# A change to a kernel

A Trainium2 kernel in Tile. Each change is traced through the code before it is run; then its result is given, and at the end why.

## The inputs

From the reference program:

~~~python
D_MODEL = 1024
BATCH = 1
SEQ = 256
DEPTH = 1
HEAD_DIM = 64
NSA_HEADS = 4
NSA_W = NSA_HEADS * HEAD_DIM
NSA_CMP_LEN = 32
NSA_CMP_STRIDE = 16
NSA_CMP_HIDDEN = 256
NSA_SEL_BLOCK = 64
NSA_TOPN = 16
NSA_WINDOW = 512
MOBA_HEADS = 4
MOBA_W = MOBA_HEADS * HEAD_DIM
MOBA_BLOCK = 256
MOBA_TOPK = 3
CONV_CH = 256
CONV_WIDTH = 31
HGRN_HEADS = 4
HGRN_KDIM = 64
HGRN_VDIM = 64
HGRN_W = HGRN_HEADS * HGRN_VDIM
HGRN_CHUNK = 64
MIX_WIDTH = NSA_W + MOBA_W + CONV_CH + HGRN_W
IN_WIDTHS = (NSA_W, HEAD_DIM, HEAD_DIM, HEAD_DIM, HEAD_DIM, HEAD_DIM, HEAD_DIM, 3 * NSA_HEADS,
             MOBA_W, MOBA_W, MOBA_W, 2 * CONV_CH, HGRN_W, HGRN_W, HGRN_W, HGRN_W)
IN_COLS = NSA_W + 6 * HEAD_DIM + 3 * NSA_HEADS + 3 * MOBA_W + 2 * CONV_CH + 4 * HGRN_W
D_FF = 4 * D_MODEL
REL_BUCKETS = 32
REL_MAX_EXACT = 16
REL_MAX_DIST = 128
N_ATTN_HEADS = NSA_HEADS + MOBA_HEADS
Q_BLOCK = 128
LN_EPS = 1e-5
RMS_EPS = 1e-6
BIG = 1e9
DEEPNORM_ALPHA = (2 * DEPTH) ** 0.25
~~~

The reference program's inputs, by name, type and shape:

~~~text
x: float32 [1, 256, 1024]
w_in: float32 [1, 1024, 2956]
nsa_cmp_pe: float32 [1, 2, 32, 64]
nsa_cmp_w1: float32 [1, 2, 2048, 256]
nsa_cmp_b1: float32 [1, 2, 256]
nsa_cmp_w2: float32 [1, 2, 256, 64]
conv_dw_w: float32 [1, 31, 256]
conv_dw_b: float32 [1, 256]
conv_ln_g: float32 [1, 256]
conv_ln_b: float32 [1, 256]
conv_pw_w: float32 [1, 256, 256]
hgrn_lb_logits: float32 [1, 256]
hgrn_norm_g: float32 [1, 256]
w_out: float32 [1, 1024, 1024]
ln1_g: float32 [1, 1024]
ln1_b: float32 [1, 1024]
w_ff1: float32 [1, 1024, 4096]
w_ff2: float32 [1, 4096, 1024]
ln2_g: float32 [1, 1024]
ln2_b: float32 [1, 1024]
rel_bias: float32 [8, 32]
~~~

## The kernel

This version passes the check below.

~~~python
from contextlib import ExitStack
import numpy as np
import concourse.bass as bass
import concourse.tile as tile
from concourse import mybir
from concourse._compat import with_exitstack
F32 = mybir.dt.float32
F32R = mybir.dt.float32r
U32 = mybir.dt.uint32
AF = mybir.ActivationFunctionType
ALU = mybir.AluOpType
PSUM = bass.MemoryType.PSUM
DRAM = bass.MemoryType.DRAM
P = 128
S = 256
D = 1024
KT = D // P
D_FF = 4096
NC_CMP = 15
LEVELS = (32, 16, 8, 4, 2, 1)
ALPHA = 2.0 ** 0.25
LN_EPS = 1e-5
RMS_EPS = 1e-6
BIG = 3.0e38
C_ID, C_MEAN, C_BLK, C_HOT, C_LEV = 0, 128, 256, 384, 768
C_END = C_LEV + 64 * len(LEVELS)
R_DW, R_DB, R_CG, R_CB, R_HG, R_G1, R_B1, R_PE, R_BC = 0, 62, 64, 66, 68, 70, 78, 86, 118
R_END = 122
def shape_constants():
    c = np.zeros((P, C_END), np.float32)
    c[:, C_ID:C_ID + P] = np.eye(P)
    c[:, C_MEAN:C_MEAN + P] = 1.0 / 256.0
    for a in (0, 64):
        c[a:a + 64, C_BLK + a:C_BLK + a + 64] = 1.0 / 64.0
    d = np.arange(383) - 127
    n = np.maximum(d, 1)
    large = 16 + (np.log(n / 16.0) / np.log(8.0) * 16 + 1e-9).astype(np.int64)
    bucket = np.where(d < 16, np.maximum(d, 0), np.minimum(large, 31))
    bucket = np.where(d < 0, 32, bucket)
    c[bucket, C_HOT + np.arange(383)] = -1.0
    s = np.arange(P)[:, None]
    for i, b in enumerate(LEVELS):
        up = np.arange(P).reshape(-1, 2, b)[:, 1].reshape(1, -1)
        ok = (s // (2 * b) == up // (2 * b)) & (s % (2 * b) < b)
        c[:, C_LEV + 64 * i:C_LEV + 64 * (i + 1)] = ok
    return c
@with_exitstack
def layer(ctx, tc, I, const, out):
    nc = tc.nc
    V, A, T, G = nc.vector, nc.scalar, nc.tensor, nc.gpsimd
    cst = ctx.enter_context(tc.tile_pool(name="cst", bufs=1))
    raws = ctx.enter_context(tc.tile_pool(name="raws", bufs=5))
    his = ctx.enter_context(tc.tile_pool(name="his", bufs=3))
    los = ctx.enter_context(tc.tile_pool(name="los", bufs=3))
    wk = ctx.enter_context(tc.tile_pool(name="wk", bufs=1))
    dr = ctx.enter_context(tc.tile_pool(name="dr", bufs=1, space=DRAM))
    ps = ctx.enter_context(tc.tile_pool(name="ps", bufs=1, space=PSUM))
    def at_(rank):
        tc.cur_priority = int(rank * 10000)
    BUFS = dict(h=8, c=3, a=6)
    def t2_(tag, name, dt=F32):
        return wk.tile([P, 2, S], dt, name=name, tag=tag, bufs=BUFS[tag])
    def log_sigmoid(dst, z):
        A.activation(dst, z, AF.Abs)
        A.activation(dst, dst, AF.Exp, scale=-1.0)
        A.activation(dst, dst, AF.Ln, bias=1.0)
        V.scalar_tensor_tensor(dst, z, 0.0, dst, op0=ALU.min, op1=ALU.subtract)
    def bank(tag, shape, bufs):
        return ps.tile(shape, F32, name=tag, tag=tag, bufs=bufs)
    def mmbank():
        return bank("mm", [P, 2, S], 2)
    def tbank(shape):
        return bank("tt", shape, 2)
    def hbank(shape):
        return bank("hg", shape, 2)
    def abank(shape):
        return bank("acc", shape, 2)
    x = I["x"][0]
    def load_x(tiles, halves):
        for c in range(0, D, D // halves):
            for t in range(2):
                nc.sync.dma_start(tiles[t][:, c:c + D // halves], x[P * t:P * t + P, c:c + D // halves])
        return tiles
    cc = cst.tile([P, C_END], F32, name="cc")
    xn = load_x([wk.tile([P, D], F32, name="xn", tag="t4", bufs=3) for _ in range(2)], 2)
    nc.scalar.dma_start(cc[:, :C_MEAN], const[:, :C_MEAN])
    nc.gpsimd.dma_start(cc[:, C_MEAN:], const[:, C_MEAN:])
    A.preload_act_table_set("natural_log_exp_and_others")
    ident = cc[:, C_ID:C_ID + P]
    mean_m = cc[:, C_MEAN:C_MEAN + P]
    blk_m = cc[:, C_BLK:C_BLK + P]
    rows = cst.tile([P, P], F32, name="rows")
    for r0, n, name in ((R_DW, 62, "conv_dw_w"), (R_DB, 2, "conv_dw_b"), (R_CG, 2, "conv_ln_g"),
                        (R_CB, 2, "conv_ln_b"), (R_HG, 2, "hgrn_norm_g"), (R_G1, 8, "ln1_g"),
                        (R_B1, 8, "ln1_b"), (R_PE, 32, "nsa_cmp_pe"), (R_BC, 4, "nsa_cmp_b1")):
        ap = I[name]
        G.dma_start(rows[r0:r0 + n, :], bass.AP(tensor=ap.tensor, offset=ap.offset, ap=[[P, n], [1, P]]))
    relb = cst.tile([8, 32], F32, name="relb")
    G.dma_start(relb, I["rel_bias"])
    class Weight:
        def __init__(self, rank, shape, pieces, step):
            at_(rank)
            a, b = shape
            self.raw = raws.tile([P, 2048], F32, name="raw")[:, :a * b].rearrange("p (a b) -> p a b", a=a)
            for i, j, k, l, src in pieces:
                nc.sync.dma_start(self.raw[:, i:j, k:l], src)
            self.h = his.tile([P, 2048], F32R, name="hi")[:, :a * b].rearrange("p (a b) -> p a b", a=a)
            self.l = los.tile([P, 2048], F32R, name="lo")[:, :a * b].rearrange("p (a b) -> p a b", a=a)
            for i in range(0, a, step):
                j = min(a, i + step)
                A.activation(self.h[:, i:j], self.raw[:, i:j], AF.Copy)
                V.tensor_tensor(self.l[:, i:j], self.raw[:, i:j], self.h[:, i:j].bitcast(F32), op=ALU.subtract)
    def w_cols(rank, w, *ranges, step=4):
        w = w.rearrange("(k p) n -> p k n", p=P)
        pieces, o = [], 0
        for a, b in ranges:
            pieces += [(k, k + step, o, o + b - a, w[:, k:k + step, a:b]) for k in range(0, KT, step)]
            o += b - a
        return Weight(rank, (KT, o), pieces, step)
    def w_rows(rank, w, r0, n):
        w = w[r0:r0 + n * P, :].rearrange("(k p) n -> p k n", p=P)
        return Weight(rank, (n, w.shape[2]), [(0, n, 0, w.shape[2], w)], 1)
    chunk_no = iter(range(100))
    def in_cols(*ranges, step=4):
        c = next(chunk_no)
        w = w_cols(R_SPLIT + c, I["w_in"][0], *ranges, step=step)
        w.rank = R_PROJ + c
        return w
    R_SPLIT, R_EVAC, R_HGRN, R_CONV, R_CMP, R_NSA, R_MOBA, R_PROJ, R_TAPS, R_WO = (
        100, 150, 200, 210, 215, 220, 230, 300, 400, 500)
    R_NORM, R_ACT, R_FSPLIT, R_FF = 600, 640, 650, 700
    xh = wk.tile([P, KT, S], F32R, name="xh", tag="xh")
    xl = wk.tile([P, KT, S], F32R, name="xl", tag="xl")
    for k in range(0, KT, 2):
        pt = (tbank if k % 4 else hbank)([P, 2, S])
        for i in range(2):
            for t in range(2):
                T.transpose(pt[:, i, P * t:P * t + P], xn[t][:, P * (k + i):P * (k + i) + P], ident)
        A.activation(xh[:, k:k + 2], pt, AF.Copy)
        V.tensor_tensor(xl[:, k:k + 2], pt, xh[:, k:k + 2].bitcast(F32), op=ALU.subtract)
    def proj_t(w, tiles=2):
        at_(w.rank)
        dst = mmbank()
        for i in range(tiles):
            for k in range(KT):
                h, l = w.h[:, k, P * i:P * i + P], w.l[:, k, P * i:P * i + P]
                T.matmul(dst[:, i], h, xh[:, k], start=(k == 0), stop=False)
                T.matmul(dst[:, i], h, xl[:, k], start=False, stop=False)
                T.matmul(dst[:, i], l, xh[:, k], start=False, stop=(k == KT - 1))
        at_(R_EVAC)
        return dst
    def proj_n(w):
        at_(w.rank)
        n = w.h.shape[2]
        dst = mmbank()
        for t in range(2):
            for k in range(KT):
                h, l = xh[:, k, P * t:P * t + P], xl[:, k, P * t:P * t + P]
                T.matmul(dst[:, t, :n], h, w.h[:, k], start=(k == 0), stop=False)
                T.matmul(dst[:, t, :n], h, w.l[:, k], start=False, stop=False)
                T.matmul(dst[:, t, :n], l, w.h[:, k], start=False, stop=(k == KT - 1))
        at_(R_EVAC)
        return dst
    def evac(tag, name, src, scale=1.0):
        dst = t2_(tag, name)
        A.activation(dst, src, AF.Copy, scale=scale)
        return dst
    mixh = wk.tile([P, KT, S], F32R, name="mixh")
    mixl = wk.tile([P, KT, S], F32R, name="mixl")
    def mixed(k, src):
        pairs = [(mixh[:, 2 * k:2 * k + 2], mixl[:, 2 * k:2 * k + 2], src)] if not isinstance(src, list) else [
            (mixh[:, 2 * k + p], mixl[:, 2 * k + p], src[p]) for p in range(2)]
        for h, l, v in pairs:
            A.activation(h, v, AF.Copy)
            V.tensor_tensor(l, v, h.bitcast(F32), op=ALU.subtract)
    flat = lambda t: t.rearrange("p a s -> p (a s)")
    at_(R_HGRN)
    pr = hbank([P, R_END])
    T.transpose(pr, rows[:R_END, :], ident[:R_END, :R_END])
    cols = cst.tile([P, R_END], F32, name="cols")
    V.tensor_copy(cols, pr)
    eps_rms = cst.tile([P, 1], F32, name="eps_rms")
    G.memset(eps_rms, RMS_EPS)
    eps_ln = cst.tile([P, 1], F32, name="eps_ln")
    G.memset(eps_ln, LN_EPS)
    def half_tiles(r):
        return [(t, p, slice(64 * r, 64 * r + 64)) for t in range(2) for p in range(2)]
    cg_w = in_cols((1676, 1932), step=2)
    ca_w = in_cols((1420, 1676))
    at_(R_CONV)
    hc = wk.tile([P, 2, 30 + S], F32, name="hc")
    G.memset(hc[:, :, :30], 0.0)
    pcg = proj_t(cg_w)
    tg = t2_("c", "tg")
    log_sigmoid(tg, pcg)
    A.activation(tg, tg, AF.Exp)
    pca = proj_t(ca_w)
    V.tensor_tensor(hc[:, :, 30:], tg, pca, op=ALU.mult)
    at_(R_TAPS)
    yc = t2_("c", "yc")
    for k in range(31):
        for i in range(2):
            w = cols[:, R_DW + 2 * k + i:R_DW + 2 * k + i + 1]
            if k == 0:
                V.tensor_scalar(yc[:, i], hc[:, i, k:k + S], w, cols[:, R_DB + i:R_DB + i + 1],
                                op0=ALU.mult, op1=ALU.add)
            else:
                V.scalar_tensor_tensor(yc[:, i], hc[:, i, k:k + S], w, yc[:, i], op0=ALU.mult, op1=ALU.add)
    at_(R_HGRN + 2)
    relT = cst.tile([33, 8], F32, name="relT")
    pb = hbank([32, 8])
    T.transpose(pb, relb, ident[:8, :8])
    V.memset(relT[32:33, :], -BIG)
    V.tensor_copy(relT[:32, :], pb)
    pb2 = hbank([8, 384])
    T.matmul(pb2, relT, cc[:33, C_HOT:C_HOT + 384], start=True, stop=True)
    relv = cst.tile([8, 384], F32, name="relv")
    V.tensor_copy(relv, pb2)
    rel_d = dr.tile([8, 384], F32, name="rel_d")
    G.dma_start(rel_d, relv)
    toep = cst.tile([P, 8, S], F32, name="toep", tag="gb", bufs=1)
    G.dma_start(toep, bass.AP(tensor=rel_d.tensor, offset=rel_d.offset, ap=[[1, P], [384, 8], [1, S]]))
    def neg_bias(h0, nh, first, step, n):
        a = toep[:, h0, S - 1 - first:]
        dims = [list(a.ap[0])] + ([[2 * S, nh]] if nh > 1 else []) + [[-step, n]]
        return bass.AP(tensor=a.tensor, offset=a.offset, ap=dims)
    n1_w = in_cols((256, 448), (512, 576))
    n2_w = in_cols((448, 512), (576, 652))
    pk = proj_t(n1_w)
    kvc = wk.tile([P, S], F32, name="kvc")
    kk = [wk.tile([P, S], F32, name=f"kk{i}") for i in range(2)]
    ksw = [wk.tile([P, S], F32, name=f"ksw{i}") for i in range(2)]
    A.activation(kvc, pk[:, 0], AF.Copy)
    V.tensor_copy(ksw[0], pk[:, 1])
    for i in range(2):
        G.memset(kk[i][:, S - 1:], 0.0)
        G.dma_start(kk[i][:64, :], kvc[64 * i:64 * i + 64, :])
        G.dma_start(kk[i][64:, :S - 1], kvc[64 * i:64 * i + 64, 1:])
    G.dma_start(ksw[1][:64, :], ksw[0][64:, :])
    G.dma_start(ksw[1][64:, :], ksw[0][:64, :])
    qn_w = in_cols((0, 256))
    pn = proj_n(n2_w)
    vn = wk.tile([P, 2, 140], F32, name="vn")
    A.activation(vn, pn[:, :, :140], AF.Copy)
    at_(R_NSA)
    gate = wk.tile([P, 2, 4, 3], F32, name="gate")
    gflat = gate.rearrange("p t h f -> p t (h f)")
    log_sigmoid(gflat, vn[:, :, 128:140])
    A.activation(gate, gate, AF.Exp)
    def scores(qT, kT, hb):
        res = []
        for t in range(2):
            n = P * (t + 1)
            pr_ = wk.tile([P, 4, n], F32, name=f"p{t}", tag="t4" if t else "a", bufs=3 if t else BUFS["a"])
            mx = wk.tile([P, 4], F32, name=f"mx{t}", tag=f"mx{t}", bufs=2)
            sm = wk.tile([P, 4], F32, name=f"sm{t}", tag=f"sm{t}", bufs=2)
            for r in range(2):
                pp = tbank([P, 2, n])
                q = slice(64 * r, 64 * r + 64)
                for h in (r, r + 2):
                    T.matmul(pp[:, h // 2], qT[q, h // 2, P * t:P * t + P], kT(h)[q, :n], start=True, stop=True)
                for h in (r, r + 2):
                    V.tensor_tensor_reduce(out=pr_[:, h], in0=pp[:, h // 2], in1=neg_bias(hb + h, 1, S - n, 1, n),
                                           op0=ALU.add, op1=ALU.min, scale=1.0, scalar=BIG, accum_out=mx[:, h:h + 1])
            for h in range(4):
                A.activation(pr_[:, h], pr_[:, h], AF.Exp, scale=-1.0, bias=mx[:, h:h + 1], accum_out=sm[:, h:h + 1])
            res.append((pr_, sm))
        return res
    def weigh(res, g):
        for t in range(2):
            pr_, sm = res[t]
            V.reciprocal(sm, sm)
            if g is not None:
                V.tensor_tensor(sm, sm, gate[:, t, :, g], op=ALU.mult)
            for h in range(4):
                A.activation(pr_[:, h], pr_[:, h], AF.Copy, scale=sm[:, h:h + 1])
    def p_trans(res):
        p0 = wk.tile([P, 4, S], F32, name="pt0", tag="t4", bufs=3)
        p1 = wk.tile([P, 4, P], F32, name="pt1", tag="a", bufs=BUFS["a"])
        for dst, t, s in ((p0[:, :, :P], 0, 0), (p0[:, :, P:], 1, 0), (p1, 1, 1)):
            pt_ = tbank([P, 4, P])
            for h in range(4):
                T.transpose(pt_[:, h], res[t][0][:, h, P * s:P * s + P], ident)
            A.activation(dst, pt_, AF.Copy)
        return p0, p1
    def pv(po, pts, vv, first, last):
        p0, p1 = pts
        for p in range(2):
            for r in range(2):
                h = 2 * p + r
                o = po[p][64 * r:64 * r + 64]
                T.matmul(o, vv(0, h), p0[:, h], start=first, stop=False)
                T.matmul(o[:, P:], vv(1, h), p1[:, h], start=False, stop=last)
    qn = evac("a", "qn", proj_t(qn_w), -0.125)
    f_w = in_cols((2188, 2444))
    q_w = in_cols((1932, 2188))
    pz = proj_t(f_w)
    at_(R_HGRN)
    logf = t2_("h", "logf")
    log_sigmoid(logf, pz)
    kf = t2_("h", "kf")
    V.tensor_tensor(kf, logf, pz, op=ALU.subtract)
    A.activation(kf, kf, AF.Exp)
    scan_m = cst.tile([P, 2 * S], F32, name="scan_m")
    G.memset(scan_m, 1.0)
    G.memset(scan_m.rearrange("p (a b) -> p a b", b=64)[:, :, 0:1], 0.0)
    cum = t2_("h", "cum")
    V.tensor_tensor_scan(flat(cum), scan_m, flat(logf), 0.0, op0=ALU.mult, op1=ALU.add)
    i_w = in_cols((2444, 2700))
    qf = evac("h", "qf", proj_t(q_w))
    g_w = in_cols((2700, 2956))
    iv = evac("h", "iv", proj_n(i_w))
    at_(R_CMP)
    blk = [wk.tile([P, 16, 32], F32, name=f"blk{i}", tag="c", bufs=BUFS["c"]) for i in range(2)]
    for i in range(2):
        G.memset(blk[i], 0.0)
        src = bass.AP(tensor=kk[i].tensor, offset=kk[i].offset, ap=[list(kk[i].ap[0]), [2, 16], [16, NC_CMP]])
        pe = cols[:, R_PE + 16 * i:R_PE + 16 * i + 16]
        V.tensor_tensor(blk[i][:, :, :NC_CMP], src, pe[:, :, None].to_broadcast([P, 16, NC_CMP]), op=ALU.add)
    w1 = I["nsa_cmp_w1"][0]
    ph = abank([P, S])
    for c in range(2):
        chunk = []
        for i in range(2):
            raw = raws.tile([P, 2048], F32, name="raw").rearrange("p (a b) -> p a b", a=8)
            nc.sync.dma_start(raw, w1[i, 1024 * c:1024 * c + 1024, :].rearrange("(k p) n -> p k n", p=P))
            chunk.append(raw)
        for j in range(8):
            for i in range(2):
                a = 64 * i + 32 * (j % 2)
                T.matmul(ph[a:a + 32, :], blk[i][:, 8 * c + j, :], chunk[i][:, j, :],
                         start=(c == 0 and j < 2), stop=(c == 1 and j >= 6))
    w2 = cst.tile([P, 2, 2, 64], F32, name="w2")
    G.dma_start(w2, I["nsa_cmp_w2"][0].rearrange("i (k p) n -> p i k n", p=P))
    w2k = cst.tile([P, 2, 2, 64], F32, name="w2k")
    for r in range(2):
        G.tensor_copy(w2k[:, :, r, :], w2[:, 0])
    hid = wk.tile([P, S], F32, name="hid", tag="s1", bufs=2)
    A.activation(hid, ph, AF.Copy)
    pht = abank([P, 2, 2, 32])
    selr = cst.tile([P, 2, 32], F32, name="selr")
    for i in range(2):
        V.tensor_tensor(selr[:, i], ident[:, 64 * i:64 * i + 32], ident[:, 64 * i + 32:64 * i + 64], op=ALU.add)
    for c in range(2):
        T.matmul(pht[:, c], hid[:, P * c:P * c + P], selr, start=True, stop=True)
    u = wk.tile([P, 2, 2, 32], F32, name="u")
    b1 = cols[:, R_BC:R_BC + 4].rearrange("p (i c) -> p c i", i=2)
    V.tensor_tensor(u, pht, b1[:, :, :, None].to_broadcast([P, 2, 2, 32]), op=ALU.add)
    u2 = wk.tile([P, 2, 2, 32], F32, name="u2")
    u3 = wk.tile([P, 2, 2, 32], F32, name="u3")
    c0 = 2.0 * float(np.sqrt(2.0 / np.pi))
    V.tensor_tensor(u2, u, u, op=ALU.mult)
    V.tensor_scalar(u2, u2, 0.044715 * c0, c0, op0=ALU.mult, op1=ALU.add)
    V.tensor_tensor(u2, u2, u, op=ALU.mult)
    log_sigmoid(u3, u2)
    A.activation(u3, u3, AF.Exp)
    V.tensor_tensor(u3, u3, u, op=ALU.mult)
    hv4 = wk.tile([P, 2, 4, 32], F32, name="hv4")
    V.tensor_copy(hv4, u3[:, :, 1][:, :, None].to_broadcast([P, 2, 4, 32]))
    pkc = abank([P, 2, 64])
    for c in range(2):
        T.matmul(pkc[:, 0, :32], w2k[:, c].rearrange("p r n -> p (r n)"), u3[:, c, 0, :], start=(c == 0), stop=(c == 1))
    for c in range(2):
        T.matmul(pkc[:, 1], hv4[:, c].rearrange("p r n -> p (r n)"), w2[:, 1, c], start=(c == 0), stop=(c == 1))
    kcT = wk.tile([P, 32], F32, name="kcT")
    V.tensor_copy(kcT, pkc[:, 0, :32])
    vc4 = wk.tile([P, 64], F32, name="vc4")
    V.tensor_copy(vc4, pkc[:, 1])
    at = wk.tile([P, 2, 4, P], F32, name="at")
    a01 = t2_("h", "a01").rearrange("p a (b s) -> p (a b) s", b=2)
    def lev_split(t, b):
        v = flat(t).rearrange("p (n u b) -> p n u b", u=2, b=b)
        return v[:, :, 0], v[:, :, 1]
    def hgrn_exp(b):
        dd = t2_("h", "dd")
        lo, up = lev_split(cum, b)
        dlo, dup = lev_split(dd, b)
        ref = lo[:, :, b - 1:b].to_broadcast(list(lo.shape))
        V.tensor_tensor(dlo, ref, lo, op=ALU.subtract)
        if b == 64:
            V.tensor_copy(dup, up)
        else:
            V.tensor_tensor(dup, up, ref, op=ALU.subtract)
        return dd
    def hgrn_qk(dd, b):
        A.activation(dd, dd, AF.Exp)
        qk = t2_("h", "qk")
        for o, e, a in zip(lev_split(qk, b), lev_split(dd, b), (lev_split(kf, b)[0], lev_split(qf, b)[1])):
            V.tensor_tensor(o, e, a, op=ALU.mult)
        return qk
    for r in range(2):
        pd = hbank([P, 4, P])
        for i, (t, p, q) in enumerate(half_tiles(r)):
            T.matmul(pd[:, i], qf[q, p, P * t:P * t + P], kf[q, p, P * t:P * t + P], start=True, stop=True)
        V.tensor_tensor(at[:, r], pd, ident[:, None, :].to_broadcast([P, 4, P]), op=ALU.mult)
    for li, b in enumerate(LEVELS):
        qk = hgrn_qk(hgrn_exp(b), b)
        up = lev_split(qk, b)[1].rearrange("p (a n) b -> p a n b", a=2)
        nb = 64 // b
        msk = cc[:, C_LEV + 64 * li:C_LEV + 64 * (li + 1)].bitcast(U32).rearrange("p (n b) -> p n b", b=b)
        for r in range(2):
            pl = hbank([P, 4, 64])
            for i, (t, p, q) in enumerate(half_tiles(r)):
                T.matmul(pl[:, i], qk[q, p, P * t:P * t + P], up[q, p, nb * t:nb * t + nb], start=True, stop=True)
            dst = at[:, r].rearrange("p a (n u b) -> p a n u b", u=2, b=b)[:, :, :, 1]
            V.copy_predicated(dst, msk[:, None].to_broadcast([P, 4, nb, b]), pl.rearrange("p a (n b) -> p a n b", b=b))
    dd = hgrn_exp(64)
    last = lambda c: cum[:, :, 64 * c + 63:64 * c + 64].to_broadcast([P, 2, 64])
    cblk = lambda t, c: t[:, :, 64 * c:64 * c + 64]
    de = t2_("h", "de")
    V.tensor_tensor(cblk(de, 0), cblk(dd, 0), last(1), op=ALU.add)
    V.tensor_tensor(cblk(de, 1), last(1), cblk(cum, 1), op=ALU.subtract)
    V.tensor_copy(cblk(de, 2), cblk(cum, 2))
    V.tensor_tensor(cblk(de, 3), cblk(cum, 3), last(2), op=ALU.add)
    qk = hgrn_qk(dd, 64)
    for r in range(2):
        pl = hbank([64, 4, 64])
        for i, (t, p, q) in enumerate(half_tiles(r)):
            T.matmul(pl[:, i], qk[q, p, P * t:P * t + 64], qk[q, p, P * t + 64:P * t + P], start=True, stop=True)
        A.activation(at[:64, r, :, 64:], pl, AF.Copy)
    A.activation(de, de, AF.Exp)
    qk = t2_("h", "qk")
    V.tensor_tensor(qk[:, :, :P], de[:, :, :P], kf[:, :, :P], op=ALU.mult)
    V.tensor_tensor(qk[:, :, P:], de[:, :, P:], qf[:, :, P:], op=ALU.mult)
    for r in range(2):
        pl = hbank([P, 2, P])
        q = slice(64 * r, 64 * r + 64)
        for p in range(2):
            T.matmul(pl[:, p], qk[q, p, :P], qk[q, p, P:], start=True, stop=True)
        A.activation(a01[:, r::2], pl, AF.Copy)
    pg = proj_t(g_w)
    gg = t2_("h", "gg")
    log_sigmoid(gg, pg)
    at_(R_HGRN + 1)
    po = [abank([P, S]) for _ in range(2)]
    for p in range(2):
        for r in range(2):
            h = 2 * p + r
            o = po[p][64 * r:64 * r + 64]
            vv = [iv[:, t, 64 * h:64 * h + 64] for t in range(2)]
            T.matmul(o[:, :P], vv[0], at[:, r, p], start=True, stop=True)
            T.matmul(o[:, P:], vv[0], a01[:, h], start=True, stop=False)
            T.matmul(o[:, P:], vv[1], at[:, r, 2 + p], start=False, stop=True)
    osq = t2_("h", "osq")
    for p in range(2):
        A.activation(osq[:, p], po[p], AF.Square)
    pm = hbank([P, 2, S])
    T.matmul(pm, blk_m, osq, start=True, stop=True)
    rs = t2_("h", "rs")
    A.activation(rs, pm, AF.Ln, bias=eps_rms)
    V.scalar_tensor_tensor(rs, rs, -0.5, gg, op0=ALU.mult, op1=ALU.add)
    A.activation(rs, rs, AF.Exp)
    for p in range(2):
        V.scalar_tensor_tensor(rs[:, p], po[p], cols[:, R_HG + p:R_HG + p + 1], rs[:, p], op0=ALU.mult, op1=ALU.mult)
    mixed(3, rs)
    at_(R_NSA + 1)
    pon = [abank([P, S]) for _ in range(2)]
    res = scores(qn, lambda h: ksw[h % 2], 0)
    weigh(res, 1)
    pv(pon, p_trans(res), lambda s, h: vn[:, s, 0:64], True, False)
    res = scores(qn, lambda h: ksw[1 - h % 2], 0)
    weigh(res, 2)
    pv(pon, p_trans(res), lambda s, h: vn[:, s, 64:128], False, False)
    pc = wk.tile([P, 2, 4, 32], F32, name="pc")
    G.memset(pc, 0.0)
    cm = wk.tile([P, 8], F32, name="cm")
    cs = wk.tile([P, 8], F32, name="cs")
    pcs = [tbank([P, 4, 32]) for _ in range(2)]
    for r in range(2):
        for i, (t, p, q) in enumerate(half_tiles(r)):
            T.matmul(pcs[r][:, i], qn[q, p, P * t:P * t + P], kcT[q, :], start=True, stop=True)
    for t in range(2):
        n = 15 if t else 7
        pct_, cmt, cst_ = pc[:, t, :, :n], cm[:, 4 * t:4 * t + 4], cs[:, 4 * t:4 * t + 4]
        for r in range(2):
            V.tensor_tensor(pc[:, t, r::2, :n], pcs[r][:, 2 * t:2 * t + 2, :n],
                            neg_bias(r, 2, 31 if t else 159, 16, n), op=ALU.add)
        V.tensor_reduce(out=cmt, in_=pct_, op=ALU.min, axis=mybir.AxisListType.X)
        V.tensor_scalar(cmt, cmt, 1.0e38, None, op0=ALU.min)
        V.tensor_tensor(pct_, cmt[:, :, None].to_broadcast([P, 4, n]), pct_, op=ALU.subtract)
        A.activation(pct_, pct_, AF.Exp)
        V.tensor_reduce(out=cst_, in_=pct_, op=ALU.add, axis=mybir.AxisListType.X)
        V.tensor_scalar(cst_, cst_, 1e-30, None, op0=ALU.max)
        V.reciprocal(cst_, cst_)
        V.tensor_tensor(cst_, cst_, gate[:, t, :, 0], op=ALU.mult)
        V.tensor_tensor(pct_, pct_, cst_[:, :, None].to_broadcast([P, 4, n]), op=ALU.mult)
    pct = tbank([P, 2, P])
    for t in range(2):
        T.transpose(pct[:, t], pc[:, t].rearrange("p h n -> p (h n)"), ident)
    pcT = wk.tile([P, 2, P], F32, name="pcT", tag="s1", bufs=2)
    V.tensor_copy(pcT, pct)
    for p in range(2):
        for r in range(2):
            h = 2 * p + r
            T.matmul(pon[p][64 * r:64 * r + 64], vc4[32 * h:32 * h + 32, :],
                     pcT[32 * h:32 * h + 32].rearrange("p t s -> p (t s)"), start=False, stop=True)
    mixed(0, pon)
    at_(R_CONV + 1)
    pw = cst.tile([P, 2, S], F32, name="pw")
    G.dma_start(pw, I["conv_pw_w"][0].rearrange("(k p) n -> p k n", p=P))
    pmn = hbank([P, S])
    for i in range(2):
        T.matmul(pmn, mean_m, yc[:, i], start=(i == 0), stop=(i == 1))
    V.tensor_tensor(yc, yc, pmn[:, None, :].to_broadcast([P, 2, S]), op=ALU.subtract)
    ysq = t2_("c", "ysq")
    A.activation(ysq, yc, AF.Square)
    pvr = hbank([P, S])
    for i in range(2):
        T.matmul(pvr, mean_m, ysq[:, i], start=(i == 0), stop=(i == 1))
    rc = wk.tile([P, S], F32, name="rc", tag="s1", bufs=2)
    A.activation(rc, pvr, AF.Ln, bias=eps_ln)
    A.activation(rc, rc, AF.Exp, scale=-0.5)
    V.tensor_tensor(yc, yc, rc[:, None, :].to_broadcast([P, 2, S]), op=ALU.mult)
    for i in range(2):
        V.tensor_scalar(yc[:, i], yc[:, i], cols[:, R_CG + i:R_CG + i + 1], cols[:, R_CB + i:R_CB + i + 1],
                        op0=ALU.mult, op1=ALU.add)
    log_sigmoid(ysq, yc)
    A.activation(ysq, ysq, AF.Exp)
    V.tensor_tensor(yc, yc, ysq, op=ALU.mult)
    pco = hbank([P, 2, S])
    for o in range(2):
        for i in range(2):
            T.matmul(pco[:, o], pw[:, i, P * o:P * o + P], yc[:, i], start=(i == 0), stop=(i == 1))
    mixed(2, pco)
    qm_w = in_cols((652, 908))
    km_w = in_cols((908, 1164))
    qm = evac("a", "qm", proj_t(qm_w), -0.125)
    vm_w = in_cols((1164, 1420))
    km = evac("a", "km", proj_t(km_w))
    at_(R_MOBA)
    res = scores(qm, lambda h: km[:, h // 2], 4)
    weigh(res, None)
    pts = p_trans(res)
    vm = evac("a", "vm", proj_n(vm_w))
    at_(R_MOBA + 1)
    pom = [abank([P, S]) for _ in range(2)]
    pv(pom, pts, lambda s, h: vm[:, s, 64 * h:64 * h + 64], True, True)
    mixed(1, pom)
    order = (2, 3, 0, 1)
    wo = {k: w_rows(R_SPLIT + next(chunk_no), I["w_out"][0], 256 * k, 2) for k in order}
    def gain_bias(n):
        gb = cst.tile([P, 2, D], F32, name="gb", tag="gb", bufs=1)
        for i, c in enumerate("gb"):
            ap = I[f"ln{n}_{c}"]
            G.dma_start(gb[:, i], bass.AP(tensor=ap.tensor, offset=ap.offset, ap=[[0, P], [1, D]]))
        return gb
    at_(R_WO)
    gb1 = gain_bias(1)
    pwo = [[flat(mmbank()) for c in range(2)], [hbank([P, 512]) for c in range(2)]]
    for ki, k in enumerate(order):
        for t in range(2):
            for c in range(2):
                sl = slice(512 * c, 512 * c + 512)
                for j in range(2):
                    h, l = mixh[:, 2 * k + j, P * t:P * t + P], mixl[:, 2 * k + j, P * t:P * t + P]
                    T.matmul(pwo[t][c], h, wo[k].h[:, j, sl], start=(ki == 0 and j == 0), stop=False)
                    T.matmul(pwo[t][c], h, wo[k].l[:, j, sl], start=False, stop=False)
                    T.matmul(pwo[t][c], l, wo[k].h[:, j, sl], start=False, stop=(ki == 3 and j == 1))
    at_(R_SPLIT + next(chunk_no))
    x1 = raws.tile([P, 2, D], F32, name="raw")
    x1 = load_x([x1[:, t] for t in range(2)], 1)
    def norm(dst, res, banks):
        st = wk.tile([P, 2, 6], F32, name="st", tag="st", bufs=2)
        for c in range(2):
            V.scalar_tensor_tensor(dst[:, 512 * c:512 * c + 512], res[:, 512 * c:512 * c + 512], ALPHA, banks[c],
                                   op0=ALU.mult, op1=ALU.add)
            V.bn_stats(st[:, c], dst[:, 512 * c:512 * c + 512])
        mv = wk.tile([P, 2], F32, name="mv", tag="mv", bufs=2)
        V.bn_aggr(mv, st)
        y = wk.tile([P, 3], F32, name="nw", tag="nw", bufs=2)
        ve = y[:, 2:3]
        V.tensor_scalar(ve, mv[:, 1:2], LN_EPS, None, op0=ALU.add)
        A.activation(y[:, 0:1], ve, AF.Ln)
        A.activation(y[:, 0:1], y[:, 0:1], AF.Exp, scale=-0.5)
        V.scalar_tensor_tensor(y[:, 1:2], y[:, 0:1], y[:, 0:1], ve, op0=ALU.mult, op1=ALU.mult)
        V.tensor_scalar(y[:, 1:2], y[:, 1:2], -0.5, 1.5, op0=ALU.mult, op1=ALU.add)
        V.tensor_tensor(y[:, 0:1], y[:, 0:1], y[:, 1:2], op=ALU.mult)
        return mv[:, 0:1], y[:, 0:1]
    x1h = wk.tile([P, KT, S], F32R, name="x1h", tag="xh")
    x1l = wk.tile([P, KT, S], F32R, name="x1l", tag="xl")
    for t in range(2):
        at_(R_NORM + t)
        r = x1[t]
        mu, rstd = norm(r, r, pwo[t])
        for k0 in range(0, KT, 4):
            V.tensor_scalar(r[:, P * k0:P * k0 + 512], r[:, P * k0:P * k0 + 512], mu, rstd, op0=ALU.subtract, op1=ALU.mult)
            pt = abank([P, 4, P])
            f = wk.tile([P, 4, P], F32, name="f1", tag="h", bufs=BUFS["h"])
            for k in range(4):
                T.transpose(pt[:, k], r[:, P * (k0 + k):P * (k0 + k) + P], ident)
            hs = x1h[:, k0:k0 + 4, P * t:P * t + P]
            for k in range(4):
                gc, bc = cols[:, R_G1 + k0 + k:R_G1 + k0 + k + 1], cols[:, R_B1 + k0 + k:R_B1 + k0 + k + 1]
                A.activation(hs[:, k], pt[:, k], AF.Identity, scale=gc, bias=bc)
                V.tensor_scalar(f[:, k], pt[:, k], gc, bc, op0=ALU.mult, op1=ALU.add)
            V.tensor_tensor(x1l[:, k0:k0 + 4, P * t:P * t + P], f, hs.bitcast(F32), op=ALU.subtract)
        at_(R_FF + 50)
        V.tensor_tensor(r, r, gb1[:, 0], op=ALU.mult)
        V.tensor_tensor(r, r, gb1[:, 1], op=ALU.add)
    NG = D_FF // 256
    po2 = [[b([P, 512]) for c in range(2)] for b in (tbank, hbank)]
    def ff1(g):
        w = w_cols(R_FSPLIT + g, I["w_ff1"][0], (256 * g, 256 * g + 256))
        w2_ = w_rows(R_FSPLIT + g + 0.5, I["w_ff2"][0], 256 * g, 2)
        at_(R_FF + 2 * g)
        pf = mmbank()
        for i in range(2):
            for k in range(KT):
                h, l = w.h[:, k, P * i:P * i + P], w.l[:, k, P * i:P * i + P]
                T.matmul(pf[:, i], h, x1h[:, k], start=(k == 0), stop=False)
                T.matmul(pf[:, i], h, x1l[:, k], start=False, stop=False)
                T.matmul(pf[:, i], l, x1h[:, k], start=False, stop=(k == KT - 1))
        at_(R_ACT)
        sq = t2_("h", "fs")
        A.activation(sq, pf, AF.Relu)
        V.tensor_tensor(sq, sq, sq, op=ALU.mult)
        hh = t2_("h", "fh", F32R)
        A.activation(hh, sq, AF.Copy)
        ll = t2_("h", "fl", F32R)
        V.tensor_tensor(ll, sq, hh.bitcast(F32), op=ALU.subtract)
        return w2_, hh, ll
    def ff2(g, w, hh, ll):
        at_(R_FF + 2 * g + 3)
        for t in range(2):
            for i in range(2):
                h, l = hh[:, i, P * t:P * t + P], ll[:, i, P * t:P * t + P]
                for c in range(2):
                    sl = slice(512 * c, 512 * c + 512)
                    T.matmul(po2[t][c], h, w.h[:, i, sl], start=(g == 0 and i == 0), stop=False)
                    T.matmul(po2[t][c], h, w.l[:, i, sl], start=False, stop=False)
                    T.matmul(po2[t][c], l, w.h[:, i, sl], start=False, stop=(g == NG - 1 and i == 1))
    prev = ff1(0)
    for g in range(1, NG):
        cur = ff1(g)
        ff2(g - 1, *prev)
        prev = cur
    ff2(NG - 1, *prev)
    at_(R_FF + 60)
    gb2 = gain_bias(2)
    for t in range(2):
        at_(R_NORM + 10 + t)
        r = x1[t]
        mu, rstd = norm(r, r, po2[t])
        for c in range(2):
            sl = slice(512 * c, 512 * c + 512)
            V.scalar_tensor_tensor(r[:, sl], r[:, sl], mu, gb2[:, 0, sl], op0=ALU.subtract, op1=ALU.mult)
            V.scalar_tensor_tensor(r[:, sl], r[:, sl], rstd, gb2[:, 1, sl], op0=ALU.mult, op1=ALU.add)
            nc.sync.dma_start(out[0, P * t:P * t + P, sl], r[:, sl])
_INS = ["x", "w_in", "nsa_cmp_pe", "nsa_cmp_w1", "nsa_cmp_b1", "nsa_cmp_w2", "conv_dw_w", "conv_dw_b",
        "conv_ln_g", "conv_ln_b", "conv_pw_w", "hgrn_norm_g", "w_out", "ln1_g", "ln1_b", "w_ff1", "w_ff2",
        "ln2_g", "ln2_b", "rel_bias"]
def kernel(**inputs):
    import concourse.bacc as bacc
    from concourse.bass_utils import run_bass_kernel_spmd
    nc = bacc.Bacc("TRN2", target_bir_lowering=False, num_devices=1)
    arrays, aps = {}, {}
    for name in _INS:
        a = np.ascontiguousarray(inputs[name])
        arrays[f"in_{name}_dram"] = a
        aps[name] = nc.dram_tensor(f"in_{name}_dram", a.shape, mybir.dt.from_np(a.dtype), kind="ExternalInput").ap()
    c = shape_constants()
    arrays["in_const_dram"] = c
    const = nc.dram_tensor("in_const_dram", c.shape, F32, kind="ExternalInput").ap()
    out = nc.dram_tensor("out_0_dram", (1, S, D), F32, kind="ExternalOutput").ap()
    with tile.TileContext(nc, schedule_with_timeline_sim=True) as tc:
        layer(tc, aps, const, out)
    r = run_bass_kernel_spmd(nc, [arrays], core_ids=[0])
    return r.results[0]["out_0_dram"]
~~~

## The check

Each version is built for the chip and then run in the instruction-level simulator with its race detector on. The run must end, and the outputs must be finite and agree with the reference within bounds. A version can fail by a data race, a semaphore race, a deadlock, NaN or inf, wrong values, a read of memory that it has not written, or a refusal by the build. The simulator fills memory that was never written with NaN and refuses most reads of bytes that still belong to an earlier tile. Tile gives a tile its slot at its first write; tiles of one tag take their slots in the order in which the code first writes them, while other ready work may be reordered; a deadlock over slots is found when the kernel is built.

## Change 1, to the kernel above

~~~diff
--- before.py
+++ after.py
@@ -84,7 +84,9 @@
     cc = cst.tile([P, C_END], F32, name="cc")
     xn = load_x([wk.tile([P, D], F32, name="xn", tag="t4", bufs=3) for _ in range(2)], 2)
     nc.scalar.dma_start(cc[:, :C_MEAN], const[:, :C_MEAN])
-    nc.gpsimd.dma_start(cc[:, C_MEAN:], const[:, C_MEAN:])
+    relb = cst.tile([8, 32], F32, name="relb")
+    nc.scalar.dma_start(relb, I["rel_bias"])
+    nc.scalar.dma_start(cc[:33, C_HOT:C_LEV], const[:33, C_HOT:C_LEV])
     A.preload_act_table_set("natural_log_exp_and_others")
     ident = cc[:, C_ID:C_ID + P]
     mean_m = cc[:, C_MEAN:C_MEAN + P]
@@ -95,8 +97,8 @@
                         (R_B1, 8, "ln1_b"), (R_PE, 32, "nsa_cmp_pe"), (R_BC, 4, "nsa_cmp_b1")):
         ap = I[name]
         G.dma_start(rows[r0:r0 + n, :], bass.AP(tensor=ap.tensor, offset=ap.offset, ap=[[P, n], [1, P]]))
-    relb = cst.tile([8, 32], F32, name="relb")
-    G.dma_start(relb, I["rel_bias"])
+    G.dma_start(cc[:, C_MEAN:C_HOT], const[:, C_MEAN:C_HOT])
+    G.dma_start(cc[:, C_LEV:], const[:, C_LEV:])
     class Weight:
         def __init__(self, rank, shape, pieces, step):
             at_(rank)
@@ -174,38 +176,6 @@
             A.activation(h, v, AF.Copy)
             V.tensor_tensor(l, v, h.bitcast(F32), op=ALU.subtract)
     flat = lambda t: t.rearrange("p a s -> p (a s)")
-    at_(R_HGRN)
-    pr = hbank([P, R_END])
-    T.transpose(pr, rows[:R_END, :], ident[:R_END, :R_END])
-    cols = cst.tile([P, R_END], F32, name="cols")
-    V.tensor_copy(cols, pr)
-    eps_rms = cst.tile([P, 1], F32, name="eps_rms")
-    G.memset(eps_rms, RMS_EPS)
-    eps_ln = cst.tile([P, 1], F32, name="eps_ln")
-    G.memset(eps_ln, LN_EPS)
-    def half_tiles(r):
-        return [(t, p, slice(64 * r, 64 * r + 64)) for t in range(2) for p in range(2)]
-    cg_w = in_cols((1676, 1932), step=2)
-    ca_w = in_cols((1420, 1676))
-    at_(R_CONV)
-    hc = wk.tile([P, 2, 30 + S], F32, name="hc")
-    G.memset(hc[:, :, :30], 0.0)
-    pcg = proj_t(cg_w)
-    tg = t2_("c", "tg")
-    log_sigmoid(tg, pcg)
-    A.activation(tg, tg, AF.Exp)
-    pca = proj_t(ca_w)
-    V.tensor_tensor(hc[:, :, 30:], tg, pca, op=ALU.mult)
-    at_(R_TAPS)
-    yc = t2_("c", "yc")
-    for k in range(31):
-        for i in range(2):
-            w = cols[:, R_DW + 2 * k + i:R_DW + 2 * k + i + 1]
-            if k == 0:
-                V.tensor_scalar(yc[:, i], hc[:, i, k:k + S], w, cols[:, R_DB + i:R_DB + i + 1],
-                                op0=ALU.mult, op1=ALU.add)
-            else:
-                V.scalar_tensor_tensor(yc[:, i], hc[:, i, k:k + S], w, yc[:, i], op0=ALU.mult, op1=ALU.add)
     at_(R_HGRN + 2)
     relT = cst.tile([33, 8], F32, name="relT")
     pb = hbank([32, 8])
@@ -224,29 +194,6 @@
         a = toep[:, h0, S - 1 - first:]
         dims = [list(a.ap[0])] + ([[2 * S, nh]] if nh > 1 else []) + [[-step, n]]
         return bass.AP(tensor=a.tensor, offset=a.offset, ap=dims)
-    n1_w = in_cols((256, 448), (512, 576))
-    n2_w = in_cols((448, 512), (576, 652))
-    pk = proj_t(n1_w)
-    kvc = wk.tile([P, S], F32, name="kvc")
-    kk = [wk.tile([P, S], F32, name=f"kk{i}") for i in range(2)]
-    ksw = [wk.tile([P, S], F32, name=f"ksw{i}") for i in range(2)]
-    A.activation(kvc, pk[:, 0], AF.Copy)
-    V.tensor_copy(ksw[0], pk[:, 1])
-    for i in range(2):
-        G.memset(kk[i][:, S - 1:], 0.0)
-        G.dma_start(kk[i][:64, :], kvc[64 * i:64 * i + 64, :])
-        G.dma_start(kk[i][64:, :S - 1], kvc[64 * i:64 * i + 64, 1:])
-    G.dma_start(ksw[1][:64, :], ksw[0][64:, :])
-    G.dma_start(ksw[1][64:, :], ksw[0][:64, :])
-    qn_w = in_cols((0, 256))
-    pn = proj_n(n2_w)
-    vn = wk.tile([P, 2, 140], F32, name="vn")
-    A.activation(vn, pn[:, :, :140], AF.Copy)
-    at_(R_NSA)
-    gate = wk.tile([P, 2, 4, 3], F32, name="gate")
-    gflat = gate.rearrange("p t h f -> p t (h f)")
-    log_sigmoid(gflat, vn[:, :, 128:140])
-    A.activation(gate, gate, AF.Exp)
     def scores(qT, kT, hb):
         res = []
         for t in range(2):
@@ -291,7 +238,84 @@
                 o = po[p][64 * r:64 * r + 64]
                 T.matmul(o, vv(0, h), p0[:, h], start=first, stop=False)
                 T.matmul(o[:, P:], vv(1, h), p1[:, h], start=False, stop=last)
+    def half_tiles(r):
+        return [(t, p, slice(64 * r, 64 * r + 64)) for t in range(2) for p in range(2)]
+    qm_w = in_cols((652, 908), step=2)
+    km_w = in_cols((908, 1164))
+    qm = evac("a", "qm", proj_t(qm_w), -0.125)
+    vm_w = in_cols((1164, 1420))
+    km = evac("a", "km", proj_t(km_w))
+    at_(R_MOBA)
+    res = scores(qm, lambda h: km[:, h // 2], 4)
+    weigh(res, None)
+    pts = p_trans(res)
+    vm = evac("a", "vm", proj_n(vm_w))
+    at_(R_MOBA + 1)
+    pom = [abank([P, S]) for _ in range(2)]
+    pv(pom, pts, lambda s, h: vm[:, s, 64 * h:64 * h + 64], True, True)
+    mixed(1, pom)
+    at_(R_HGRN)
+    pr = hbank([P, R_END])
+    T.transpose(pr, rows[:R_END, :], ident[:R_END, :R_END])
+    cols = cst.tile([P, R_END], F32, name="cols")
+    V.tensor_copy(cols, pr)
+    eps_rms = cst.tile([P, 1], F32, name="eps_rms")
+    G.memset(eps_rms, RMS_EPS)
+    eps_ln = cst.tile([P, 1], F32, name="eps_ln")
+    G.memset(eps_ln, LN_EPS)
+    cg_w = in_cols((1676, 1932))
+    ca_w = in_cols((1420, 1676))
+    at_(R_CONV)
+    hc = wk.tile([P, 2, 30 + S], F32, name="hc")
+    G.memset(hc[:, :, :30], 0.0)
+    pcg = proj_t(cg_w)
+    tg = t2_("c", "tg")
+    log_sigmoid(tg, pcg)
+    A.activation(tg, tg, AF.Exp)
+    pca = proj_t(ca_w)
+    V.tensor_tensor(hc[:, :, 30:], tg, pca, op=ALU.mult)
+    at_(R_TAPS)
+    yc = t2_("c", "yc")
+    for k in range(31):
+        for i in range(2):
+            w = cols[:, R_DW + 2 * k + i:R_DW + 2 * k + i + 1]
+            if k == 0:
+                V.tensor_scalar(yc[:, i], hc[:, i, k:k + S], w, cols[:, R_DB + i:R_DB + i + 1],
+                                op0=ALU.mult, op1=ALU.add)
+            else:
+                V.scalar_tensor_tensor(yc[:, i], hc[:, i, k:k + S], w, yc[:, i], op0=ALU.mult, op1=ALU.add)
+    n1_w = in_cols((256, 448), (512, 576))
+    n2_w = in_cols((448, 512), (576, 652))
+    pk = proj_t(n1_w)
+    kvc = wk.tile([P, S], F32, name="kvc")
+    kk = [wk.tile([P, S], F32, name=f"kk{i}") for i in range(2)]
+    ksw = [wk.tile([P, S], F32, name=f"ksw{i}") for i in range(2)]
+    A.activation(kvc, pk[:, 0], AF.Copy)
+    V.tensor_copy(ksw[0], pk[:, 1])
+    for i in range(2):
+        G.memset(kk[i][:, S - 1:], 0.0)
+        G.dma_start(kk[i][:64, :], kvc[64 * i:64 * i + 64, :])
+        G.dma_start(kk[i][64:, :S - 1], kvc[64 * i:64 * i + 64, 1:])
+    G.dma_start(ksw[1][:64, :], ksw[0][64:, :])
+    G.dma_start(ksw[1][64:, :], ksw[0][:64, :])
+    qn_w = in_cols((0, 256))
+    pn = proj_n(n2_w)
+    vn = wk.tile([P, 2, 140], F32, name="vn")
+    A.activation(vn, pn[:, :, :140], AF.Copy)
+    at_(R_NSA)
+    gate = wk.tile([P, 2, 4, 3], F32, name="gate")
+    gflat = gate.rearrange("p t h f -> p t (h f)")
+    log_sigmoid(gflat, vn[:, :, 128:140])
+    A.activation(gate, gate, AF.Exp)
     qn = evac("a", "qn", proj_t(qn_w), -0.125)
+    at_(R_NSA + 1)
+    pon = [abank([P, S]) for _ in range(2)]
+    res = scores(qn, lambda h: ksw[h % 2], 0)
+    weigh(res, 1)
+    pv(pon, p_trans(res), lambda s, h: vn[:, s, 0:64], True, False)
+    res = scores(qn, lambda h: ksw[1 - h % 2], 0)
+    weigh(res, 2)
+    pv(pon, p_trans(res), lambda s, h: vn[:, s, 64:128], False, False)
     f_w = in_cols((2188, 2444))
     q_w = in_cols((1932, 2188))
     pz = proj_t(f_w)
@@ -366,6 +390,40 @@
     V.tensor_copy(kcT, pkc[:, 0, :32])
     vc4 = wk.tile([P, 64], F32, name="vc4")
     V.tensor_copy(vc4, pkc[:, 1])
+    pc = wk.tile([P, 2, 4, 32], F32, name="pc")
+    G.memset(pc, 0.0)
+    cm = wk.tile([P, 8], F32, name="cm")
+    cs = wk.tile([P, 8], F32, name="cs")
+    pcs = [tbank([P, 4, 32]) for _ in range(2)]
+    for r in range(2):
+        for i, (t, p, q) in enumerate(half_tiles(r)):
+            T.matmul(pcs[r][:, i], qn[q, p, P * t:P * t + P], kcT[q, :], start=True, stop=True)
+    for t in range(2):
+        n = 15 if t else 7
+        pct_, cmt, cst_ = pc[:, t, :, :n], cm[:, 4 * t:4 * t + 4], cs[:, 4 * t:4 * t + 4]
+        for r in range(2):
+            V.tensor_tensor(pc[:, t, r::2, :n], pcs[r][:, 2 * t:2 * t + 2, :n],
+                            neg_bias(r, 2, 31 if t else 159, 16, n), op=ALU.add)
+        V.tensor_reduce(out=cmt, in_=pct_, op=ALU.min, axis=mybir.AxisListType.X)
+        V.tensor_scalar(cmt, cmt, 1.0e38, None, op0=ALU.min)
+        V.tensor_tensor(pct_, cmt[:, :, None].to_broadcast([P, 4, n]), pct_, op=ALU.subtract)
+        A.activation(pct_, pct_, AF.Exp)
+        V.tensor_reduce(out=cst_, in_=pct_, op=ALU.add, axis=mybir.AxisListType.X)
+        V.tensor_scalar(cst_, cst_, 1e-30, None, op0=ALU.max)
+        V.reciprocal(cst_, cst_)
+        V.tensor_tensor(cst_, cst_, gate[:, t, :, 0], op=ALU.mult)
+        V.tensor_tensor(pct_, pct_, cst_[:, :, None].to_broadcast([P, 4, n]), op=ALU.mult)
+    pct = tbank([P, 2, P])
+    for t in range(2):
+        T.transpose(pct[:, t], pc[:, t].rearrange("p h n -> p (h n)"), ident)
+    pcT = wk.tile([P, 2, P], F32, name="pcT", tag="s1", bufs=2)
+    V.tensor_copy(pcT, pct)
+    for p in range(2):
+        for r in range(2):
+            h = 2 * p + r
+            T.matmul(pon[p][64 * r:64 * r + 64], vc4[32 * h:32 * h + 32, :],
+                     pcT[32 * h:32 * h + 32].rearrange("p t s -> p (t s)"), start=False, stop=True)
+    mixed(0, pon)
     at = wk.tile([P, 2, 4, P], F32, name="at")
     a01 = t2_("h", "a01").rearrange("p a (b s) -> p (a b) s", b=2)
     def lev_split(t, b):
@@ -453,58 +511,16 @@
     for p in range(2):
         V.scalar_tensor_tensor(rs[:, p], po[p], cols[:, R_HG + p:R_HG + p + 1], rs[:, p], op0=ALU.mult, op1=ALU.mult)
     mixed(3, rs)
-    at_(R_NSA + 1)
-    pon = [abank([P, S]) for _ in range(2)]
-    res = scores(qn, lambda h: ksw[h % 2], 0)
-    weigh(res, 1)
-    pv(pon, p_trans(res), lambda s, h: vn[:, s, 0:64], True, False)
-    res = scores(qn, lambda h: ksw[1 - h % 2], 0)
-    weigh(res, 2)
-    pv(pon, p_trans(res), lambda s, h: vn[:, s, 64:128], False, False)
-    pc = wk.tile([P, 2, 4, 32], F32, name="pc")
-    G.memset(pc, 0.0)
-    cm = wk.tile([P, 8], F32, name="cm")
-    cs = wk.tile([P, 8], F32, name="cs")
-    pcs = [tbank([P, 4, 32]) for _ in range(2)]
-    for r in range(2):
-        for i, (t, p, q) in enumerate(half_tiles(r)):
-            T.matmul(pcs[r][:, i], qn[q, p, P * t:P * t + P], kcT[q, :], start=True, stop=True)
-    for t in range(2):
-        n = 15 if t else 7
-        pct_, cmt, cst_ = pc[:, t, :, :n], cm[:, 4 * t:4 * t + 4], cs[:, 4 * t:4 * t + 4]
-        for r in range(2):
-            V.tensor_tensor(pc[:, t, r::2, :n], pcs[r][:, 2 * t:2 * t + 2, :n],
-                            neg_bias(r, 2, 31 if t else 159, 16, n), op=ALU.add)
-        V.tensor_reduce(out=cmt, in_=pct_, op=ALU.min, axis=mybir.AxisListType.X)
-        V.tensor_scalar(cmt, cmt, 1.0e38, None, op0=ALU.min)
-        V.tensor_tensor(pct_, cmt[:, :, None].to_broadcast([P, 4, n]), pct_, op=ALU.subtract)
-        A.activation(pct_, pct_, AF.Exp)
-        V.tensor_reduce(out=cst_, in_=pct_, op=ALU.add, axis=mybir.AxisListType.X)
-        V.tensor_scalar(cst_, cst_, 1e-30, None, op0=ALU.max)
-        V.reciprocal(cst_, cst_)
-        V.tensor_tensor(cst_, cst_, gate[:, t, :, 0], op=ALU.mult)
-        V.tensor_tensor(pct_, pct_, cst_[:, :, None].to_broadcast([P, 4, n]), op=ALU.mult)
-    pct = tbank([P, 2, P])
-    for t in range(2):
-        T.transpose(pct[:, t], pc[:, t].rearrange("p h n -> p (h n)"), ident)
-    pcT = wk.tile([P, 2, P], F32, name="pcT", tag="s1", bufs=2)
-    V.tensor_copy(pcT, pct)
-    for p in range(2):
-        for r in range(2):
-            h = 2 * p + r
-            T.matmul(pon[p][64 * r:64 * r + 64], vc4[32 * h:32 * h + 32, :],
-                     pcT[32 * h:32 * h + 32].rearrange("p t s -> p (t s)"), start=False, stop=True)
-    mixed(0, pon)
     at_(R_CONV + 1)
     pw = cst.tile([P, 2, S], F32, name="pw")
     G.dma_start(pw, I["conv_pw_w"][0].rearrange("(k p) n -> p k n", p=P))
-    pmn = hbank([P, S])
+    pmn = mmbank()[:, 0]
     for i in range(2):
         T.matmul(pmn, mean_m, yc[:, i], start=(i == 0), stop=(i == 1))
     V.tensor_tensor(yc, yc, pmn[:, None, :].to_broadcast([P, 2, S]), op=ALU.subtract)
     ysq = t2_("c", "ysq")
     A.activation(ysq, yc, AF.Square)
-    pvr = hbank([P, S])
+    pvr = mmbank()[:, 0]
     for i in range(2):
         T.matmul(pvr, mean_m, ysq[:, i], start=(i == 0), stop=(i == 1))
     rc = wk.tile([P, S], F32, name="rc", tag="s1", bufs=2)
@@ -517,26 +533,12 @@
     log_sigmoid(ysq, yc)
     A.activation(ysq, ysq, AF.Exp)
     V.tensor_tensor(yc, yc, ysq, op=ALU.mult)
-    pco = hbank([P, 2, S])
+    pco = mmbank()
     for o in range(2):
         for i in range(2):
             T.matmul(pco[:, o], pw[:, i, P * o:P * o + P], yc[:, i], start=(i == 0), stop=(i == 1))
     mixed(2, pco)
-    qm_w = in_cols((652, 908))
-    km_w = in_cols((908, 1164))
-    qm = evac("a", "qm", proj_t(qm_w), -0.125)
-    vm_w = in_cols((1164, 1420))
-    km = evac("a", "km", proj_t(km_w))
-    at_(R_MOBA)
-    res = scores(qm, lambda h: km[:, h // 2], 4)
-    weigh(res, None)
-    pts = p_trans(res)
-    vm = evac("a", "vm", proj_n(vm_w))
-    at_(R_MOBA + 1)
-    pom = [abank([P, S]) for _ in range(2)]
-    pv(pom, pts, lambda s, h: vm[:, s, 64 * h:64 * h + 64], True, True)
-    mixed(1, pom)
-    order = (2, 3, 0, 1)
+    order = (1, 0, 2, 3)
     wo = {k: w_rows(R_SPLIT + next(chunk_no), I["w_out"][0], 256 * k, 2) for k in order}
     def gain_bias(n):
         gb = cst.tile([P, 2, D], F32, name="gb", tag="gb", bufs=1)
@@ -546,7 +548,7 @@
         return gb
     at_(R_WO)
     gb1 = gain_bias(1)
-    pwo = [[flat(mmbank()) for c in range(2)], [hbank([P, 512]) for c in range(2)]]
+    pwo = [[flat(mmbank()) for c in range(2)], [tbank([P, 512]) for c in range(2)]]
     for ki, k in enumerate(order):
         for t in range(2):
             for c in range(2):
@@ -584,7 +586,7 @@
         mu, rstd = norm(r, r, pwo[t])
         for k0 in range(0, KT, 4):
             V.tensor_scalar(r[:, P * k0:P * k0 + 512], r[:, P * k0:P * k0 + 512], mu, rstd, op0=ALU.subtract, op1=ALU.mult)
-            pt = abank([P, 4, P])
+            pt = (abank if k0 else hbank)([P, 4, P])
             f = wk.tile([P, 4, P], F32, name="f1", tag="h", bufs=BUFS["h"])
             for k in range(4):
                 T.transpose(pt[:, k], r[:, P * (k0 + k):P * (k0 + k) + P], ident)
~~~

### Trace

1. Hunks in diff order:
- Constants: the single `cc[:, C_MEAN:]` load becomes `cc[:33, C_HOT:C_LEV]` on the scalar queue plus `cc[:, C_MEAN:C_HOT]` and `cc[:, C_LEV:]` on gpsimd; `relb` moves up and onto scalar.
- The convolution projections and taps, `cols`, the eps tiles, `half_tiles` and the first NSA projections leave their early place.
- MoBA comes first (`qm_w` now with `step=2`), then `cols`, conv, NSA projections, `gate`, `qn`; tags `a`, `t4`, `c`, `mm`, `tt`, `hg`, `acc`, among others.
- `pon` and its two `pv` calls move above the HGRN projections and above the `R_CMP` block; tags `acc`, `tt`, `t4`, `a`.
- `pc`, `pcs`, `pcT`, the last matmuls into `pon` and `mixed(0, pon)` move to just after `vc4`.
- `pmn`, `pvr`, `pco` go from tag `hg` to `mm`.
- The old MoBA block goes; `order` becomes `(1, 0, 2, 3)`.
- `pwo[1]` goes from `hg` to `tt`; `pt` in the norm loop alternates between `hg` and `acc`.

2. Is every byte of `cc` that is read still loaded? Columns 0–127 come from the first scalar load, 128–383 from gpsimd, 384–767 on rows 0–32 from scalar, and 768 to 1151 from gpsimd. The only reader of 384–767 is `T.matmul(pb2, relT, cc[:33, C_HOT:C_HOT + 384], ...)`, rows 0–32 and columns 384–767. `mean_m` spans 128–255, `blk_m` 256–383, and the masks start at 768. The unloaded rows 33–127 of the hot columns have no reader, so this closes.

3. Are names bound before use? `scores`, `weigh`, `p_trans`, `pv` are defined before MoBA, and `neg_bias`, `toep` before them. `weigh(res, None)` skips the `gate` read, so the later definition of `gate` does no harm. `half_tiles` is defined before `pcs`; `cols` is written before the taps, `blk` and `b1`; `kcT`, `vc4` and `gate` are assigned before the moved `pc` block. `ksw`, `vn` and `qn` exist before the moved `pv` calls. No name fails.

4. Tag `a`, 6 slots: `qm`, `km`, `p0`, `pt1`, `vm`, `qn`, then `p0` of the selected branch takes the slot of `qm`, which is last read in the MoBA scores. The second branch goes on the same way over dead MoBA tiles. Tag `t4`, 3 slots: `xn` twice, MoBA `p1`, then `pt0` takes the first `xn` slot, whose last reader is the transpose into `pt`. No circle there. Tag `c`, 3 slots: `tg`, `yc`, `blk0`, `blk1` (slot of `tg`, read last by the product into `hc`), `ysq` (a slot of a `blk`, once the `ph` matmuls have read it).

5. Tag `acc`: `return bank("acc", shape, 2)` gives two slots. First writes in the code after the change come in this order: `pom[0]`, `pom[1]`, `pon[0]`, `pon[1]`, `ph`, `pht`, `pkc`, `po[0]`, `po[1]`, then the norm tiles. Before, the order was `ph`, `pht`, `pkc`, `po`, `pon`, `pom`. Question: can `ph` get a slot while `pon` is open?

6. Trip by hand. `pom[0]` and `pom[1]` take slots 0 and 1 and are written by `pv(pom, pts, ...)`. Their last readers are the ACT copies and the subtractions of `mixed(1, pom)`, which depend on nothing later, so both slots return. `pon[0]` and `pon[1]` then take slots 0 and 1 at the first `pv(pon, p_trans(res), lambda s, h: vn[:, s, 0:64], True, False)`, whose p loop writes both.

7. When does `pon` release? Its accessors after that are the second `pv`, the matmuls `T.matmul(pon[p][64 * r:64 * r + 64], vc4[32 * h:32 * h + 32, :], pcT..., start=False, stop=True)`, and the reads in `mixed(0, pon)`. A tile frees its slot only after all of its accessors, so both slots stay taken until `mixed(0, pon)` has read them.

8. What does that last matmul need? `vc4` is written by `V.tensor_copy(vc4, pkc[:, 1])`, and `pcT` comes from `pc`, from `pcs`, which multiplies `qn` by `kcT`, written by `V.tensor_copy(kcT, pkc[:, 0, :32])`. `pkc = abank([P, 2, 64])` is a tile of tag `acc`. It is computed from `u3`, which comes from `u`, from `pht = abank([P, 2, 2, 32])`, from `hid`, from `ph = abank([P, S])`. No hunk alters these three `abank` lines: the `R_CMP` block down to `vc4` lies between hunks as it was.

9. Does a reorder open a way out? `ph` could avoid the wait only by being first written before `pon[1]`. Tiles of one tag are first written in code order, and `pv(pon, ...)` stands before the `ph` matmuls. Priorities do not invert it: `R_CMP` is 215 and `R_NSA + 1` is 221, so `ph` is the more urgent work, yet its place in the tag is fifth. Could `pon[1]` be kept waiting? Nothing would hold it, and even then `ph` stays behind it. So `ph` waits for `pon[0]` or `pon[1]`, each waits for its `vc4` matmul, and that waits for `ph`. The circle closes for both slots, since both p values use `vc4` and `pcT`.

10. Remaining places. `pmn = mmbank()[:, 0]` and `pvr` are [P, S] views of one bank each; `pco` is [P, 2, S], 2 KiB, as `pco[:, o]` needs. `mmbank` has two slots, and `pmn` is released by the subtraction from `yc`. `pwo[1]` on `tt` takes [P, 512] fp32, one bank each; `po2` then takes `tt` and `hg` after the norm has read `pwo`, and the `hg` `pt` tiles are read by the ACT and VectorE operations before that. PSUM remains four tags of two banks, eight in all, the count that the Trainium skill gives per partition.

11. `order = (1, 0, 2, 3)` keeps `start` at `ki == 0` and `stop` at `ki == 3`, with `wo` keyed by k, so the sum over the four mixers is complete. `toep` and `gb1` share one slot of tag `gb`; the last read of `toep` is `neg_bias` in the `pc` block, which precedes `gain_bias(1)` in the code, so it would be freed if that block ran.

12. Weighing. Operands, shapes and constants hold up. The fault is the `acc` ring: `pon` keeps both slots open across the block that must produce `kcT` and `vc4` through three further `acc` tiles. It depends on no timing and is met while slots are assigned, before any value is computed. The forecast is a deadlock over PSUM slots, found when the kernel is built.

Verdict before the run: it deadlocks (chance of passing: 2 in 100).

### Result

The version deadlocked.

~~~text
DeadlockException: Deadlock detected!
Tile gb_1597 (needed by I-1598, InstDMACopy from kernel.py::547) is waiting for a slot of tag 'gb' (without tag= or offset=, a tile's tag is its name) of pool 'cst' (bufs=1); all of that tag's slots are held by toep_142.
Tile acc_1163 (needed by I-1168, InstMatmult from kernel.py::355) is waiting for a slot of tag 'acc' (without tag= or offset=, a tile's tag is its name) of pool 'ps' (bufs=2); all of that tag's slots are held by acc_807, acc_808.
Tile ysq_1541 (needed by I-1542, InstActivation from kernel.py::522) is waiting for a slot of tag 'c' of pool 'wk' (bufs=3); all of that tag's slots are held by blk0_1157, blk1_1158, yc_541.
Tile raw_1700 (needed by I-1701, InstDMACopy from kernel.py::82) is waiting for a slot of tag 'raw' (without tag= or offset=, a tile's tag is its name) of pool 'raws' (bufs=5); all of that tag's slots are held by raw_1164, raw_1166, raw_1184, raw_1186, raw_1589.
Tile hi_1591 (needed by I-1593, InstActivation from kernel.py::113) is waiting for a slot of tag 'hi' (without tag= or offset=, a tile's tag is its name) of pool 'his' (bufs=3); all of that tag's slots are held by hi_1567, hi_1575, hi_1583.
If the tiles on a line above must be live at the same time, raise bufs= for their tag or give some of them another tag.
  line 667, in kernel: with tile.TileContext(nc, schedule_with_timeline_sim=True) as tc:
~~~

## Trying a fix

Step 9 found this circle: `acc_1163` is `ph`, and the holders `acc_807` and `acc_808` are `pon[0]` and `pon[1]`. The repair takes `ph`, `pht` and `pkc` out of tag `acc` while `pon` is open; tag `hg` has only short-lived tiles there.

~~~diff
--- before.py
+++ after.py
@@ -343,5 +343,5 @@
         V.tensor_tensor(blk[i][:, :, :NC_CMP], src, pe[:, :, None].to_broadcast([P, 16, NC_CMP]), op=ALU.add)
     w1 = I["nsa_cmp_w1"][0]
-    ph = abank([P, S])
+    ph = hbank([P, S])
     for c in range(2):
         chunk = []
@@ -362,5 +362,5 @@
     hid = wk.tile([P, S], F32, name="hid", tag="s1", bufs=2)
     A.activation(hid, ph, AF.Copy)
-    pht = abank([P, 2, 2, 32])
+    pht = hbank([P, 2, 2, 32])
     selr = cst.tile([P, 2, 32], F32, name="selr")
     for i in range(2):
@@ -382,5 +382,5 @@
     hv4 = wk.tile([P, 2, 4, 32], F32, name="hv4")
     V.tensor_copy(hv4, u3[:, :, 1][:, :, None].to_broadcast([P, 2, 4, 32]))
-    pkc = abank([P, 2, 64])
+    pkc = hbank([P, 2, 64])
     for c in range(2):
         T.matmul(pkc[:, 0, :32], w2k[:, c].rearrange("p r n -> p (r n)"), u3[:, c, 0, :], start=(c == 0), stop=(c == 1))
~~~

In tag `hg`, `ph` follows `pr` and precedes `pd`; neither needs `pon`. `hid`, `u`, `kcT` and `vc4` release the three tiles, so `pon` can finish and `po` gets its slots. The shapes fit one bank and PSUM stays at eight. The `gb`, `c`, `raw` and `hi` waits should clear behind it. The risk is a second circle among the reordered rings or a race that the deadlock hid; none shows in the code order. Chance of passing: 87 in 100.

The patched version passed the check.

The run confirms the forecast: the build found no deadlock and the outputs passed; the patched version was not run on a chip. The patch cures the fault for the check and keeps the moved blocks. It puts `pd` behind the compression tiles in `hg`. Moving the two early `pv(pon, ...)` branches below `vc4` is another place to mend, which no run tested.

## Why change 1 failed

The rule, from the check's terms and the deadlock message: a tile holds its slot until its last accessor, and the tiles of one tag are first written in code order. An accumulation left open must not hold every slot of a tag that the inputs of its closing matmul still need. In the passing kernel, `ph`, `pht` and `pkc` stood before `pon` in tag `acc`, so they were released without waiting for it.

On a chip. The build stops while the instructions are being ordered, so no program exists and nothing reaches a chip.

The trace in hindsight. The deciding steps 5 to 9 hold, and the message settles the doubt of step 9: no reorder frees a way.

The waits on `c`, `gb`, `raw` and `hi` were followers of the one on `acc`: with only the three `abank` calls changed, the patched version passes, so the deadlock hid no second fault that the check meets.

To carry over. When a move changes the order in which the tiles of a tag are first written, list those first writes in the new order. If open tiles hold all slots of the tag, and each of them still has an accessor that needs a tile later in the same tag, the build deadlocks.
